# A change to a kernel

A Trainium2 kernel in raw Bass. Each change is traced through the code before it is run; then its result is given, and at the end why.

## The inputs

From the reference program:

~~~python
D_MODEL = 2048
BATCH = 1
SEQ = 512
DEPTH = 2
GRID_W = 64
HEAD_DIM = 128
A_HEADS = 8
A_KV_HEADS = 2
B_HEADS = 4
B_Q_LORA = 512
B_KV_LORA = 256
B_NOPE = 128
B_ROPE = 64
B_V = 128
C_HEADS = 4
WIN_ROWS = 8
WIN_COLS = 16
D_MIX = A_HEADS * HEAD_DIM + B_HEADS * B_V + C_HEADS * HEAD_DIM
Q_BLOCK = 128
ROPE_THETA = 10000.0
NORM_EPS = 1e-6
IN_SPLITS = (
    A_HEADS * HEAD_DIM,
    A_KV_HEADS * HEAD_DIM,
    A_KV_HEADS * HEAD_DIM,
    A_HEADS * HEAD_DIM,
    B_Q_LORA,
    B_KV_LORA,
    B_ROPE,
    B_HEADS * B_V,
    C_HEADS * HEAD_DIM,
    C_HEADS * HEAD_DIM,
    C_HEADS * HEAD_DIM,
    C_HEADS * HEAD_DIM,
)
D_IN = sum(IN_SPLITS)
D_MIX_2 = D_MODEL
EPS = 1e-6
SWA_HEAD_DIM = 64
SWA_HEADS = D_MIX_2 // 2 // SWA_HEAD_DIM
SWA_KV_HEADS = 4
SWA_GROUP = SWA_HEADS // SWA_KV_HEADS
SWA_WIDTH = SWA_HEADS * SWA_HEAD_DIM
SWA_KV_WIDTH = SWA_KV_HEADS * SWA_HEAD_DIM
WINDOW = 128
ROT_DIM = SWA_HEAD_DIM // 4
ROPE_THETA_2 = 500000.0
SG_GROUPS = 8
def setup_inputs(seed=0):
    out = dict(first_inputs(seed))
    for name, value in second_inputs(seed + 1).items():
        if name != "x":
            out[name + "_2"] = value
    return out
def setup_inputs(seed=0):
    import zlib
    import numpy as np
    out = dict(_drawn_inputs(seed))
    spreads = {}
    factors = {'b_mod_2': 4.894,
     'g_post_2': 4.7,
     'swa_sinks_2': 37.338,
     'sg_b_2': 4.845,
     'sg_ln_g_2': 8.0,
     'sg_ln_b_2': 47.18,
     'gla_b_gate_2': 6.691,
     'gla_norm_g_2': 5.774}
    for name, (base, spread) in spreads.items():
        noise = np.random.default_rng([zlib.crc32(name.encode()), seed]).standard_normal(out[name].shape)
        drawn = base * np.exp(spread * noise) if base else spread * noise
        out[name] = __import__('jax').numpy.asarray(drawn.astype(out[name].dtype))
    for name, factor in factors.items():
        out[name] = (out[name] * factor).astype(out[name].dtype)
    return out
~~~

## The kernel

This version passes the check below. Parts that the changes do not touch are left out, as marked.

~~~python
from contextlib import ExitStack
import numpy as np
import concourse.bass as bass
from concourse import mybir
F32 = mybir.dt.float32
F32R = mybir.dt.float32r
I32 = mybir.dt.int32
ALU = mybir.AluOpType
ACT = mybir.ActivationFunctionType
AX = mybir.AxisListType
P = 128
SEQ = 512
TT = SEQ // P
DM = 2048
KC = DM // P
PW = 512
ND = KC // 2
RS, RH = 2, 4
NOUT = DM // PW
NIN, NIN2 = 12, 11
NINS = NIN, NIN2
NP, NP2 = NIN + NOUT, NIN2 + NOUT
EPS = 1e-6
HD = 128
# ... lines 25 to 27 left out
DIN1 = 5952
# ... lines 29 to 35 stand in the diff
RPB_R, RPB_C = 15, 31
RPB_P = 2 * GRID_W - 1
GM = 14
MASKED = -1e30
S_H, S_KV, S_D, ROT = 16, 4, 64, 16
# ... lines 41 to 46 stand in the diff
GELU_A, GELU_B = 0.044715, 0.7978845608028654
class Count:
    def __init__(self, sem, per, credit=0):
        self.sem, self.per, self.credit = sem, per, credit
        self.made = 0
    def at(self, blk, l, n):
        return l * self.per[blk] + (self.credit + n + (2 * self.per[0] if blk else 0))
    def next(self):
        self.made += 1
        return self.sem
    def now(self, blk, l):
        return self.at(blk, l, self.made)
# ... lines 59 to 82 left out
    band = np.where((dist >= 0) & (dist < P), 0.0, -MASKED)
    band = band.astype(np.float32)
# ... lines 85 to 90 left out
        half = CHUNK >> (n + 1)
# ... lines 92 to 100 left out
def build(nc, io, only_first=False):
    with ExitStack() as ctx:
# ... lines 103 to 107 left out
        def sb(name, shape, dt=F32, at=None):
            size = int(np.prod(shape[1:])) * 4
            offset = place[0] if at is None else at
            t = nc.alloc_sbuf_tensor_at(name, shape, dt, offset=offset, align_bytes=4)
            if at is None:
                sb_at[name] = offset
                place[0] += size
                assert place[0] <= base + arena_bytes, (name, place[0] - base)
            return t
# ... lines 117 to 120 left out
        Y = sb("Y", [P, TT, DM])
# ... lines 122 to 130 left out
        ident = sb("ident", [P, P])
# ... lines 132 to 141 left out
        nmx = sb("nmx", [P, 4, 2])
        sm = sb("sm", [P, 4])
        ri = sb("ri", [P, 4, 2])
        wmod_at = sb_at["wmod"]
        band = sb("band", [P, 2 * P], at=wmod_at)
        sinks = sb("sinks", [P, S_H], at=wmod_at + 1024)
# ... lines 148 to 150 left out
        pos_f = sb("pos_f", [P, TT], at=wmod_at + 2128)
        freq = sb("freq", [P, ROT // 2], at=wmod_at + 2144)
        bias_c = sb("bias_c", [P, SG_G], at=wmod_at + 2176)
# ... lines 154 to 164 stand in the diff
            names = "abcd"[:len(shape)]
            v = of[:, first:first + size]
            if len(shape) == 1:
                return v
            return v.rearrange(f"p ({' '.join(names)}) -> p {' '.join(names)}",
                               **{n: s for n, s in zip(names, shape)})
        xs = view(0, TT, DM)
        probs = view(PP, 4, SEQ)
        probsT = view(PP + 2048, 4, SEQ)
        tanh_tmp = view(ZT, 2, PW)
        rpb_pad = view(ZV, RPB_P)
        bank = [ctx.enter_context(nc.psum_tensor(f"bank{i}", [P, 512], F32)) for i in range(8)]
        LIN, JOB, OUTB, SCORE, TURN = bank[0:4], bank[0:2], bank[2:4], bank[4:6], bank[6:8]
# ... lines 178 to 183 stand in the diff
        mod_dram = nc.dram_tensor("mod_rows", (2, 3 * DM), F32, kind="Internal").ap()
        x_dram = io["out"].rearrange("o (t p) d -> p (o t) d", p=P)
        x_in = io["x"].rearrange("o (t p) d -> p (o t) d", p=P)
        def sem(name):
            return ctx.enter_context(nc.semaphore(name))
        def count(name, per1, per2=None, credit=0):
            return Count(sem(name), (per1, per1 if per2 is None else per2), credit)
# ... lines 191 to 201 left out
        w_used = count("w_used", NP * (ND - 1), NP2 * (ND - 1), credit=RH - 1)
        lin_done = count("lin_done", NP * TT, NP2 * TT, credit=1)
        lin_free = [count(f"lin_free{t}", NP, NP2, credit=1) for t in range(TT)]
# ... lines 205 to 220 stand in the diff
        XS_READY, A_READY, BTM_READY, QPE_READY = 0, 8, 9, 10
# ... lines 222 to 261 left out
        dve_link = count("dve_link", DVE_LINKS1, DVE_LINKS2)
        aside = {}
        def apart(eng):
            if eng not in aside:
                aside[eng] = sem(f"aside{len(aside)}")
            eng.sem_inc(aside[eng], 1)
# ... lines 268 to 286 left out
        def tok(t):
            return slice(t * P, (t + 1) * P)
# ... lines 289 to 296 left out
        BR_A = dict(name="A", first=16, heads=A_H, scores=scores_a,
# ... lines 298 to 300 left out
        def turn_job(srcs, width, dst, scale=1.0):
            return ("turn", srcs, width, dst, scale)
        def mm_job(groups, n, dst, scale=1.0):
# ... lines 304 to 318 left out
        JOBS_B2 = [mm_job([(cqT[:, r, tok(t)], wuq_h[:, r, :, B_NOPE:]) for r in range(4)], B_H * B_ROPE,
# ... lines 320 to 324 left out
                  [mm_job([(ckvT[:, r, tok(t)], wukv_h[:, r, :, B_NOPE:]) for r in range(2)], SEQ, v_b[:, t, :])
                   for t in range(TT)]
        JOBS_B3 = [turn_job([qpe[:, t, h * B_ROPE:(h + 1) * B_ROPE] for t in range(TT)], B_ROPE, qpT[0:B_ROPE, h, :])
# ... lines 328 to 349 stand in the diff
        gelu_tmp = view(ZT, TT * PW)
        qk_g, vv_g = view(ZV, TT, 2, G_H * G_DK), view(ZK, TT, G_H * G_DV)
        gate_w, gate_b, gla_g = view(PP + 3136, 256), view(PP + 3392, 256), view(PP + 3648, G_DV)
# ... lines 353 to 371 left out
        JOBS_QC = [turn_job([qc_g[:, 2 * pr + i, tok(hp)] for i in range(2) for hp in range(2)], P,
                            qcT[:, 2 * pr:2 * pr + 2, :, :].rearrange("p t h n -> p (t h n)")) for pr in range(2)]
        @block.sync
        def _(sp):
# ... lines 376 to 463 left out
            with sp.Fori(0, 2) as l:
# ... lines 465 to 481 left out
                with sp.Fori(3, 7) as p:
                    for j in range(ND):
# ... lines 484 to 490 stand in the diff
                spread(ln_b, io["sg_ln_b_2"][one, :], sg_in)
# ... lines 492 to 516 left out
        def _(pe):
# ... lines 518 to 549 left out
            def job(blk, l, n, jb):
# ... lines 551 to 557 left out
                else:
                    for r, (lhs, rhs) in enumerate(parts):
                        mm = pe.matmul(JOB[n % 2][0:lhs.shape[-1], 0:width], lhs, rhs, start=(r == 0), stop=(r == len(parts) - 1))
                mm.then_inc(job_done.sem, 1)
            def score(blk, l, br, i):
                u = br["first"] + i
# ... lines 564 to 586 stand in the diff
                n = 4 * br["heads"]
# ... lines 588 to 596 left out
                pe.wait_ge(fin_done.sem, fin_done.at(blk, l, br["first"] + n))
# ... lines 598 to 616 left out
            with pe.Fori(0, 2) as l:
# ... lines 618 to 629 left out
                pe.wait_ge(job_ev.sem, job_ev.at(0, l, BR_C["j0"] + 8))
# ... lines 631 to 664 left out
                pe.wait_ge(job_ev.sem, job_ev.at(0, l, n))
                attention(0, l, BR_B)
                panel(0, l, NIN, src=Y, n0=KC)
# ... lines 668 to 673 stand in the diff
                    mm = pe.matmul(OUTB[n % 2][:, c:c + w], lhs, rhs, start=True, stop=True)
                mm.then_inc(ajob_done.sem, 1)
            def decay_sums(l, n, level, pr):
                ajob(l, n, [(gsum[:, level, :], la[:, 2 * pr + i, :], i * 256, 256) for i in range(2)])
            def level_turns(l, g, level, t):
# ... lines 679 to 683 left out
                for w in range(2):
                    for hp in range(2):
                        src = qk_g[:, t, w, tok(hp)] if level == LEVELS else qke[:, s % 2, t % 2, w, tok(hp)]
                        mm = pe.transpose(TURN[g % 2][:, tok(2 * w + hp)], src, ident[:, :])
                mm.then_inc(gt_done.sem, 1)
# ... lines 689 to 695 stand in the diff
                    for e in range(2):
                        half = slice(e * G_DK, (e + 1) * G_DK)
                        mm = pe.matmul(LEVEL[g % 2][e][:, tok(hp)], qkT[half, g % 2, 2 + hp, :], qkT[half, g % 2, hp, :],
# ... lines 699 to 705 stand in the diff
                pe.wait_ge(sg_in.sem, sg_in.at(1, l, 96))
                for pr in range(2):
                    pe.wait_ge(job_ev.sem, job_ev.at(1, l, n + 1 + pr + 1 - 2))
# ... lines 709 to 711 left out
                    mm.then_inc(job_done.sem, 1)
                pe.wait_ge(gla_in.sem, gla_in.at(1, l, 32))
                pe.wait_ge(prep.sem, prep.at(1, l, LA_READY + 1))
                for n_, (level, pr) in enumerate(((CUM, 0), (CUM, 1), (TAIL, 0), (TAIL, 1))):
                    decay_sums(l, n_, level, pr)
                ajob(l, 4, [(la[:, t, tok(hp)], gsum[:, CUM, CHUNK - 1:P:CHUNK], hp * 8 + 2 * t, 2)
# ... lines 718 to 728 stand in the diff
                            h = 2 * hp + e
                            mm = pe.matmul(JOB[c % 2][e * G_DK:(e + 1) * G_DK, tok(hp)],
                                           kt_g[half, t, h * G_DK:(h + 1) * G_DK], vv_g[half, t, tok(h)],
                                           start=True, stop=True)
                    mm.then_inc(job_done.sem, 1)
# ... lines 734 to 736 left out
                for g in range(len(order) + 1):
# ... lines 738 to 743 left out
                                decay_sums(l, 5 + k, k % LEVELS, k // LEVELS)
# ... lines 745 to 751 stand in the diff
                    apart(pe)
                    for h in range(G_H):
                        hp, e = h // 2, h % 2
# ... lines 755 to 762 left out
            with pe.Fori(0, 2) as l:
                pe.wait_ge(small_in.sem, small_in.at(1, l, 96))
                pe.wait_ge(lin_free[0].sem, lin_free[0].at(1, l, 0))
                job(1, l, 0, turn_job([rows[0:88, :]], P, None))
                pe.wait_ge(job_ev.sem, job_ev.at(1, l, 1))
                panel(1, l, 0, src=xs)
                apart(pe)
                with pe.Fori(1, 7) as p:
# ... lines 771 to 784 stand in the diff
                banks_free(l, NIN2, 1)
# ... lines 786 to 797 stand in the diff
                pe.wait_ge(prep.sem, prep.at(1, l, Y_READY + 1))
                panel(1, l, NIN2, src=Y, n0=KC)
# ... lines 800 to 803 left out
        def _(act):
# ... lines 805 to 826 left out
            def take_copy(dst, width=PW, blk=0):
                def go(l, p):
# ... lines 829 to 834 stand in the diff
                    for t in range(TT):
                        act.wait_ge(lin_done.sem, lin_done.at(blk, l, p * TT + t + 1))
                        if t >= 2:
                            act.wait_ge(lin_free[t - 2].sem, lin_free[t - 2].at(blk, l, p + 1))
                        act.activation(tanh_tmp[:, t % 2, :], LIN[t][:, :], ACT.Tanh, scale=0.5)\
                           .then_inc(tanh_done.sem, 1)
# ... lines 841 to 859 left out
                def go(k):
                    act.wait_ge(xp_done.sem, xp_done.at(blk, l, n0 + k + 1))
                    s = scale if isinstance(scale, float) else scale[:, k:k + 1]
                    act.activation(act_hi[:, k, :], XP[k % 4][:, :], ACT.Copy, scale=s).then_inc(xp_hi.sem, 1)
                return go
            def turned_mod(l):
                def go(k):
                    act.wait_ge(xp_done.sem, xp_done.at(1, l, k + 1))
                    act.wait_ge(xp_free.sem, xp_free.at(1, l, k + 1 - 2))
                    act.activation(turn_tmp[:, k % 2, :], XP[k % 4][:, :], ACT.Identity, scale=cols[:, k:k + 1],
                                   bias=cols[:, KC + k:KC + k + 1]).then_inc(xp_hi.sem, 1)
                return go
            def exp(blk, l, br, i):
                u = br["first"] + i
                act.wait_ge(max_done.sem, max_done.at(blk, l, u + 1))
                act.wait_ge(turn_done.sem, turn_done.at(blk, l, u + 1 - 4))
                kw = dict(bias=nmx[:, u % 4, 1:2])
                if br["name"] == "A":
# ... lines 878 to 894 stand in the diff
                for i in range(n + 2):
                    if i >= 2:
# ... lines 897 to 902 stand in the diff
                    act.wait_ge(sq_done.sem, sq_done.at(blk, l, TT + (p - NINS[blk]) * TT + t - 1))
                    act.wait_ge(lin_done.sem, lin_done.at(blk, l, p * TT + t + 1))
                    act.activation((mprod, macc)[t % 2][:, :], LIN[t][:, :], ACT.Square,
                                   accum_out=ss[:, bass.ds(TT + t * NOUT + p - NINS[blk], 1)]).then_inc(sq_done.sem, 1)
            act.sem_inc(exp_done.sem, exp_done.credit)
# ... lines 908 to 938 left out
            def sines(l):
                def go(j):
                    if j == 5:
                        act.wait_ge(angles_done.sem, angles_done.at(1, l, 1))
                        act.activation(rot[:, 1, :, :], rtmp[:, 2, :, :], ACT.Sin).then_inc(rot_done.sem, 1)
                        act.activation(rot[:, 0, :, :], rtmp[:, 3, :, :], ACT.Sin).then_inc(rot_done.sem, 1)
                return go
# ... lines 946 to 988 left out
            with act.Fori(0, 2) as l:
                square_sums(1, l)
# ... lines 991 to 1003 stand in the diff
                def cg_high(j):
                    if j == 3:
                        act.wait_ge(cg_in.sem, cg_in.at(1, l, 16))
                        act.activation(cgw_hi[:, :, :], cgw[:, :, :], ACT.Copy).then_inc(cg_hi.sem, 1)
# ... lines 1008 to 1017 left out
        def _(dve):
# ... lines 1019 to 1041 left out
            def take_copy(dst, width=PW, blk=0):
                def go(l, p):
# ... lines 1044 to 1049 stand in the diff
                    for t in range(TT):
                        dve.wait_ge(tanh_done.sem, tanh_done.at(blk, l, n(p) * TT + t + 1))
                        dve.scalar_tensor_tensor(out=Y[:, t, bass.ds(ycol(p), PW)], in0=tanh_tmp[:, t % 2, :], scalar=1.0,
                                                 in1=LIN[t][:, :], op0=ALU.add, op1=ALU.mult)\
                           .then_inc(lin_free[t].sem, 1)
# ... lines 1055 to 1081 left out
                def go(k):
                    dve.wait_ge(xp_hi.sem, xp_hi.at(blk, l, n0 + k + 1))
                    s = scale if isinstance(scale, float) else scale[:, k:k + 1]
                    dve.scalar_tensor_tensor(out=act_lo[:, k, :], in0=XP[k % 4][:, :], scalar=s,
                                             in1=act_hi[:, k, :].bitcast(F32), op0=ALU.mult, op1=ALU.subtract)\
                       .then_inc(xp_free.sem, 1)
                return go
            def turned_mod(l):
                def go(k):
                    dve.wait_ge(xp_hi.sem, xp_hi.at(1, l, k + 1))
                    dve.tensor_copy(act_hi[:, k, :], turn_tmp[:, k % 2, :]).then_inc(dve_link.next(), 1)
                    dve.wait_ge(dve_link.sem, dve_link.now(1, l))
                    dve.tensor_tensor(act_lo[:, k, :], turn_tmp[:, k % 2, :], act_hi[:, k, :].bitcast(F32), ALU.subtract)\
                       .then_inc(xp_free.sem, 1)
                return go
# ... lines 1097 to 1107 left out
            def row_max(blk, l, br, i):
# ... lines 1109 to 1112 left out
                if br["name"] == "C":
                    bias = g_c[:, h, 6 - 2 * t:14 - 2 * t, :].rearrange("p m k -> p (m k)")
                    apart(dve)
                    dve.tensor_tensor_reduce(s, s, bias, 1.0, 3.0e38, ALU.add, ALU.min, nm).then_inc(max_done.sem, 1)
                elif br["name"] == "A":
# ... lines 1118 to 1139 stand in the diff
                dve.scalar_tensor_tensor(out=y, in0=OUTB[u % 2][:, 0:dv], scalar=ri[:, u % 4, 0:1], in1=y,
                                         op0=ALU.mult, op1=ALU.mult).then_inc(fin_done.sem, 1)
            def attention(blk, l, br, early=None):
                n = 4 * br["heads"]
                for i in range(n + 3):
                    if early and i % 4 == 0 and i < n:
                        early(i // 4)
                    if i < n:
                        row_max(blk, l, br, i)
                    if i >= 3:
                        finish(blk, l, br, i - 3)
# ... lines 1151 to 1208 left out
                def go(j):
                    if j < 6:
                        a_sums(l, j - 2)
                    elif j == 6:
                        rsqrt(0, l, TT * (A_H + A_KV), HD)
                        dve.tensor_scalar(rsq[:, :, :], rs[:, 0:40].rearrange("p (t h) -> p t h", t=TT)[:, :, 0:A_H],
                                          SC_A, None, ALU.mult).then_inc(dve_link.next(), 1)
                    else:
                        a_rope(l, 0)
                return go
            def a_between2(l):
                def go(j):
                    if j < 5:
                        a_rope(l, j - 1)
# ... lines 1223 to 1299 left out
                dve.wait_ge(job_ev.sem, job_ev.at(0, l, BR_B["j0"] + 11))
# ... lines 1301 to 1323 left out
            def angles(l):
# ... lines 1325 to 1327 left out
                def go(j):
# ... lines 1329 to 1349 left out
                       .then_inc(dve_link.next(), 1)
# ... lines 1351 to 1356 stand in the diff
                dve.wait_ge(rot_done.sem, rot_done.at(1, l, 2))
# ... lines 1358 to 1392 left out
            def norm_between(l):
# ... lines 1394 to 1423 left out
                                done.then_inc(dve_link.next(), 1)
# ... lines 1425 to 1462 stand in the diff
                dve.wait_ge(soft_act.sem, soft_act.at(1, l, 2))
# ... lines 1464 to 1470 left out
                for n in range(2):
                    dve.wait_ge(ajob_ev.sem, ajob_ev.at(1, l, 2 + n + 1))
# ... lines 1473 to 1488 stand in the diff
                                                       scalar=decay[:, hp, c:c + 1], in1=JOB[c % 2][:, tok(hp)],
                                                       op0=ALU.mult, op1=ALU.add)
                        if hp == 0:
                            ins.then_inc(dve_link.next(), 1)
# ... lines 1493 to 1555 left out
            with dve.Fori(0, 2) as l:
# ... lines 1557 to 1561 left out
                dve.tensor_tensor(cols[:, 16:32], cols[:, 16:32], cols[:, 48:64], ALU.add).then_inc(dve_link.next(), 1)
                dve.tensor_scalar(bias_c[:, :], cols[:, 80:88], 0.5, None, ALU.mult).then_inc(dve_link.next(), 1)
                dve.wait_ge(dve_link.sem, dve_link.now(1, l))
                dve.scalar_tensor_tensor(out=cols[:, 0:16], in0=cols[:, 32:48], scalar=1.0, in1=cols[:, 0:16],
                                         op0=ALU.add, op1=ALU.mult).then_inc(dve_link.next(), 1)
# ... lines 1567 to 1589 stand in the diff
                panel(1, l, 10, take_copy(lambda t, p: vv_g[:, t, :], blk=1), between=norm_between(l))
                for t in range(TT):
                    dve.wait_ge(lin_free[t].sem, lin_free[t].at(1, l, NIN2))
# ... lines 1593 to 1671 left out
def kernel(**inputs):
# ... lines 1673 to 1677 left out
    band, freq, sums, masks = tables_2()
    arrays |= {"rope_a": rope_a, "rope_b": rope_b, "near_mask": near, "band": band, "freq": freq,
               "gla_sums": sums, "gla_masks": masks}
    io = {name: nc.dram_tensor(f"in_{name}", a.shape, mybir.dt.from_np(a.dtype), kind="ExternalInput").ap()
          for name, a in arrays.items()}
    io["out"] = nc.dram_tensor("out_0", (1, SEQ, DM), F32, kind="ExternalOutput").ap()
# ... lines 1684 to 1686 left out
~~~

## The check

Each version is built for the chip and then run in the instruction-level simulator with its race detector on. The run must end, and the outputs must be finite and agree with the reference within bounds. A version can fail by a data race, a semaphore race, a deadlock, NaN or inf, wrong values, a read of memory that it has not written, or a refusal by the build. The simulator fills memory that was never written with NaN and refuses most reads of bytes that still belong to an earlier tile.

## Change 1, to the kernel above

~~~diff
--- before.py
+++ after.py
@@ -29,7 +29,7 @@
 A_Q0, B_CQ0, B_CKV0, B_G0, C_Q0 = 0, 2560, 3072, 3392, 3904
 B_CKV_W = B_KV + B_ROPE
 LEAD = 2
-DVE_LINKS1, DVE_LINKS2 = 236, 334
+DVE_LINKS1, DVE_LINKS2 = 236, 302
 SC_A, SC_B, SC_C = HD ** -0.5, (B_NOPE + B_ROPE) ** -0.5, HD ** -0.5
 Y_B, Y_C = 1024, 1536
 UNITS = 64
@@ -41,6 +41,7 @@
 S_SC = S_D ** -0.5
 SG_G, SG_C = 8, 64
 G_H, G_DK, G_DV, G_RANK, CHUNK = 4, 64, 128, 16, 64
+PAIRS = S_H // 2 * TT
 LEVELS = 6
 CUM, TAIL = LEVELS, LEVELS + 1
 SU0, CG0, Z0 = 1536, 3584, 3600
@@ -154,11 +155,10 @@
         bnst = sb("bnst", [P, TT, 6], at=wmod_at + 2208)
         mv = sb("mv", [P, TT, 2], at=wmod_at + 2304)
         decay = sb("decay", [P, 2, 8], at=wmod_at + 2336)
-        es = sb("es", [P, 4], at=wmod_at + 2400)
+        sums_s = sb("sums_s", [P, 4, 2], at=wmod_at + 2400)
         cgw = sb("cgw", [P, KC, G_RANK], at=wmod_at + 2432)
         cgw_hi = sb("cgw_hi", [P, KC, G_RANK], F32R, at=sb_at["mprod"])
         cgw_lo = sb("cgw_lo", [P, KC, G_RANK], F32R, at=sb_at["mprod"] + 4 * KC * G_RANK)
-        den = sb("den", [P, 4], at=wmod_at + 2416)
         PP, ZQ, ZT, ZK, ZV = 0, 4096, 8192, 10240, 12288
         def view(first, *shape, of=zone):
             size = int(np.prod(shape))
@@ -178,6 +178,7 @@
         PAST = [bank[0:2], bank[6:8]]
         LEVEL = [bank[4:6], bank[0:2]]
         XP = bank[4:8]
+        PAIR_SCORE, PAIR_TURN, PAIR_OUT, PAIR_JOB = [bank[2:4], bank[4:6]], bank[6:8], bank[1], bank[0]
         MSUM = bank[7]
         rpb_dram = nc.dram_tensor("rpb_pad", (2 * C_H * RPB_R, RPB_P), F32, kind="Internal").ap()
         g_dram = nc.dram_tensor("rpb_tiles", (2, P, C_H, GM, GRID_W), F32, kind="Internal").ap()
@@ -205,16 +206,16 @@
         xp_done = count("xp_done", 2 * KC)
         xp_hi = count("xp_hi", 2 * KC)
         xp_free = count("xp_free", 2 * KC, credit=4)
-        J1, J2 = 46, 39
+        J1, J2 = 46, 29
         job_done = count("job_done", J1, J2)
         job_ev = count("job_ev", J1, J2, credit=2)
-        score_done = count("score_done", UNITS)
-        max_done = count("max_done", UNITS)
-        exp_done = count("exp_done", UNITS, credit=2)
-        turn_done = count("turn_done", UNITS, credit=4)
-        pt_done = count("pt_done", UNITS, credit=2)
-        pv_done = count("pv_done", UNITS, credit=4)
-        fin_done = count("fin_done", UNITS, credit=2)
+        score_done = count("score_done", UNITS, PAIRS)
+        max_done = count("max_done", UNITS, 2 * PAIRS)
+        exp_done = count("exp_done", UNITS, PAIRS, credit=2)
+        turn_done = count("turn_done", UNITS, PAIRS, credit=4)
+        pt_done = count("pt_done", UNITS, PAIRS, credit=2)
+        pv_done = count("pv_done", UNITS, PAIRS, credit=4)
+        fin_done = count("fin_done", UNITS, PAIRS, credit=2)
         sq_done = count("sq_done", TT + TT * NOUT, TT + TT * NOUT)
         tanh_done = count("tanh_done", 16, 16)
         prep = count("prep", 15, 18, credit=TT)
@@ -328,22 +329,20 @@
                    for h in range(B_H)]
         assert 1 + len(JOBS_C + JOBS_AK + JOBS_AQ + JOBS_B1 + JOBS_B2 + JOBS_B3) == J1
         q_s, kv_s = view(ZQ, TT, S_H * S_D), view(ZV, TT, 2 * S_KV * S_D)
-        qT_s, kT_s = view(ZT, 4, SEQ), view(ZK, S_KV, SEQ)
+        def by_pairs(ap):
+            return ap.rearrange("p (r g d) -> p g r d", r=4, g=2)
         def keys_of(n):
             return [n] if n == 0 else [n - 1, n]
-        def scores_s(h, n):
-            ks = keys_of(n)
-            return [(qT_s[0:S_D, h % 4, tok(n)], kT_s[0:S_D, h // 4, ks[0] * P:(ks[-1] + 1) * P])]
-        BR_S = dict(name="S", first=0, heads=S_H, scores=scores_s, y=0, j0=1, blk=1,
-                    v=lambda h, kt: kv_s[:, kt, (S_KV + h // 4) * S_D:(S_KV + h // 4 + 1) * S_D])
-        def tiles_of(br, i):
-            return keys_of(i % 4) if br["name"] == "S" else list(range(TT))
-        def dv_of(br):
-            return S_D if br["name"] == "S" else HD
-        JOBS_SK = [turn_job([kv_s[:, t, g * S_D:(g + 1) * S_D] for t in range(TT)], S_D, kT_s[0:S_D, g, :])
-                   for g in range(S_KV)]
-        JOBS_SQ = [turn_job([q_s[:, t, h * S_D:(h + 1) * S_D] for t in range(TT)], S_D, qT_s[0:S_D, h % 4, :], -S_SC)
-                   for h in range(S_H)]
+        qT_p, kT_p = view(ZT, 4, SEQ), view(ZK, 2, SEQ)
+        probs_p, probsT_p = view(PP, 3, 2, 2 * P + 4), view(PP + 2048, 4, SEQ)
+        SINK = 2 * P
+        J_KT, J_QT = 1, 3
+        def pair_heads(hp):
+            return 8 * (hp // 4) + hp % 4, 8 * (hp // 4) + 4 + hp % 4
+        def turned_pair(n):
+            if n < J_QT:
+                return kv_s, n - J_KT, kT_p[:, n - J_KT, :]
+            return q_s, n - J_QT, qT_p[:, (n - J_QT) % 4, :]
         u_g, v_g = view(ZQ, TT, PW), view(ZQ + 2048, TT, PW)
         sg_wt, sg_wT = view(PP, SG_G, P), view(PP + 1024, SG_G, P)
         ln_g, ln_b = view(PP + 2048, PW), view(PP + 2560, PW)
@@ -484,7 +483,7 @@
                         double(1, l, p, j, io["w_in_2"], (p - 3) * PW + Z0)
                 for j in range(ND):
                     double(1, l, 7, j, io["w_in_2"], SU0)
-                sp.wait_ge(fin_done.sem, fin_done.at(1, l, UNITS))
+                sp.wait_ge(fin_done.sem, fin_done.at(1, l, PAIRS))
                 apart(sp)
                 sp.dma_start(sg_wt, io["sg_w_2"][one].rearrange("o g t s -> t (o g) s")).then_inc(sg_in.sem, 16)
                 spread(ln_g, io["sg_ln_g_2"][one, :], sg_in)
@@ -564,23 +563,23 @@
                 pe.wait_ge(exp_done.sem, exp_done.at(blk, l, u + 1 - 2))
                 parts = br["scores"](i // 4, i % 4)
                 for r, (lhs, rhs) in enumerate(parts):
-                    mm = pe.matmul(SCORE[u % 2][:, 0:P * len(tiles_of(br, i))], lhs, rhs, start=(r == 0),
+                    mm = pe.matmul(SCORE[u % 2][:, 0:P * len(range(TT))], lhs, rhs, start=(r == 0),
                                    stop=(r == len(parts) - 1))
                 mm.then_inc(score_done.sem, 1)
             def turn(blk, l, br, i):
                 u = br["first"] + i
                 pe.wait_ge(exp_done.sem, exp_done.at(blk, l, u + 1))
                 pe.wait_ge(pt_done.sem, pt_done.at(blk, l, u + 1 - 2))
-                for kt in range(len(tiles_of(br, i))):
+                for kt in range(len(range(TT))):
                     mm = pe.transpose(TURN[u % 2][:, tok(kt)], probs[:, u % 4, tok(kt)], ident[:, :])
                 mm.then_inc(turn_done.sem, 1)
             def pv(blk, l, br, i):
                 u = br["first"] + i
                 pe.wait_ge(pt_done.sem, pt_done.at(blk, l, u + 1))
                 pe.wait_ge(fin_done.sem, fin_done.at(blk, l, u + 1 - 2))
-                tiles = tiles_of(br, i)
+                tiles = range(TT)
                 for n, kt in enumerate(tiles):
-                    mm = pe.matmul(OUTB[u % 2][:, 0:dv_of(br)], probsT[:, u % 4, tok(n)], br["v"](i // 4, kt),
+                    mm = pe.matmul(OUTB[u % 2][:, 0:HD], probsT[:, u % 4, tok(n)], br["v"](i // 4, kt),
                                    start=(n == 0), stop=(n == len(tiles) - 1))
                 mm.then_inc(pv_done.sem, 1)
             def attention(blk, l, br, early=None):
@@ -668,6 +667,59 @@
                 apart(pe)
                 with pe.Fori(NIN + 1, NP) as p:
                     panel(0, l, p)
+            def pair_job(l, n):
+                x, c, _ = turned_pair(n)
+                pe.wait_ge(job_ev.sem, job_ev.at(1, l, n))
+                apart(pe)
+                for t in range(TT):
+                    mm = pe.transpose(PAIR_JOB[:, tok(t)], x[:, t, tok(c)], ident[:, :])
+                mm.then_inc(job_done.sem, 1)
+            def pair_score(l, i):
+                hp, n = i // 4, i % 4
+                ks = keys_of(n)
+                w = P * len(ks)
+                pe.wait_ge(exp_done.sem, exp_done.at(1, l, i + 1 - 2))
+                for e in range(2):
+                    half = slice(e * S_D, (e + 1) * S_D)
+                    mm = pe.matmul(PAIR_SCORE[i % 2][e][:, SINK - w:SINK], qT_p[half, hp % 4, tok(n)],
+                                   kT_p[half, hp // 4, ks[0] * P:(ks[-1] + 1) * P], start=True, stop=True)
+                mm.then_inc(score_done.sem, 1)
+            def pair_turn(l, i):
+                nk = len(keys_of(i % 4))
+                pe.wait_ge(exp_done.sem, exp_done.at(1, l, i + 1))
+                pe.wait_ge(pt_done.sem, pt_done.at(1, l, i + 1 - 2))
+                for e in range(2):
+                    for x in range(nk):
+                        c = SINK - (nk - x) * P
+                        mm = pe.transpose(PAIR_TURN[i % 2][:, tok(e * nk + x)], probs_p[:, i % 3, e, c:c + P], ident[:, :])
+                mm.then_inc(turn_done.sem, 1)
+            def pair_pv(l, i):
+                ks = keys_of(i % 4)
+                pe.wait_ge(pt_done.sem, pt_done.at(1, l, i + 1))
+                pe.wait_ge(fin_done.sem, fin_done.at(1, l, i + 1 - 4))
+                for e, h in enumerate(pair_heads(i // 4)):
+                    v = (S_KV + h // 4) * S_D
+                    c = i % 4 * P + e * S_D
+                    for x, kt in enumerate(ks):
+                        mm = pe.matmul(PAIR_OUT[:, c:c + S_D], probsT_p[:, i % 4, tok(e * len(ks) + x)], kv_s[:, kt, v:v + S_D],
+                                       start=(x == 0), stop=(x == len(ks) - 1))
+                mm.then_inc(pv_done.sem, 1)
+            def swa(l):
+                for n in range(J_KT, J_QT + 1):
+                    pair_job(l, n)
+                for i in range(PAIRS + 3):
+                    if i % 4 == 0 and i < PAIRS:
+                        hp = i // 4
+                        if hp + 1 < S_H // 2:
+                            pair_job(l, J_QT + hp + 1)
+                        pe.wait_ge(job_ev.sem, job_ev.at(1, l, J_QT + hp + 1))
+                    if i < PAIRS:
+                        pair_score(l, i)
+                    if 2 <= i < PAIRS + 2:
+                        pair_turn(l, i - 2)
+                    if i >= 3:
+                        pair_pv(l, i - 3)
+                pe.wait_ge(fin_done.sem, fin_done.at(1, l, PAIRS))
             def ajob(l, n, parts):
                 pe.wait_ge(ajob_ev.sem, ajob_ev.at(1, l, n + 1 - 2))
                 for lhs, rhs, c, w in parts:
@@ -689,7 +741,7 @@
             def level_scores(l, g):
                 pe.wait_ge(gte_done.sem, gte_done.at(1, l, g + 1))
                 if g == 1:
-                    pe.wait_ge(job_ev.sem, job_ev.at(1, l, 39))
+                    pe.wait_ge(job_ev.sem, job_ev.at(1, l, 29))
                 if g >= 2:
                     pe.wait_ge(gm_done.sem, gm_done.at(1, l, g + 1 - 2))
                 for hp in range(2):
@@ -699,7 +751,7 @@
                                        start=True, stop=True)
                 mm.then_inc(gs_done.sem, 1)
             def gla(l):
-                n = 27
+                n = 17
                 pe.wait_ge(cg_lo.sem, cg_lo.at(1, l, 1))
                 job(1, l, n, JOB_CG)
                 pe.wait_ge(job_ev.sem, job_ev.at(1, l, n + 1))
@@ -718,11 +770,11 @@
                             for hp in range(2) for t in range(TT)])
                 for pr in range(2):
                     pe.wait_ge(prep.sem, prep.at(1, l, QC_READY + pr + 1))
-                    job(1, l, 30 + pr, JOBS_QC[pr])
+                    job(1, l, 20 + pr, JOBS_QC[pr])
                 pe.wait_ge(ge_done.sem, ge_done.at(1, l, 2))
                 for c in range(7):
                     t, half = c // 2, slice(c % 2 * CHUNK, (c % 2 + 1) * CHUNK)
-                    pe.wait_ge(job_ev.sem, job_ev.at(1, l, 32 + c + 1 - 2))
+                    pe.wait_ge(job_ev.sem, job_ev.at(1, l, 22 + c + 1 - 2))
                     apart(pe)
                     for hp in range(2):
                         for e in range(2):
@@ -745,7 +797,7 @@
                     if g >= 1:
                         level_scores(l, g - 1)
                 pe.wait_ge(ga_done.sem, ga_done.at(1, l, 24))
-                pe.wait_ge(job_ev.sem, job_ev.at(1, l, 39))
+                pe.wait_ge(job_ev.sem, job_ev.at(1, l, 29))
                 for t in range(TT):
                     if t >= 2:
                         pe.wait_ge(go_free.sem, go_free.at(1, l, t + 1 - 2))
@@ -771,14 +823,7 @@
                     panel(1, l, p)
                 banks_free(l, 7, 1)
                 pe.wait_ge(prep.sem, prep.at(1, l, S_READY + 1))
-                j0 = BR_S["j0"]
-                for n, jb in enumerate(JOBS_SK + JOBS_SQ[0:1]):
-                    job(1, l, j0 + n, jb)
-                def next_queries2(h):
-                    if h + 1 < S_H:
-                        job(1, l, j0 + 5 + h, JOBS_SQ[h + 1])
-                    pe.wait_ge(job_ev.sem, job_ev.at(1, l, j0 + 5 + h))
-                attention(1, l, BR_S, next_queries2)
+                swa(l)
                 apart(pe)
                 with pe.Fori(7, 11) as p:
                     panel(1, l, p)
@@ -786,12 +831,12 @@
                 pe.wait_ge(gla_in.sem, gla_in.at(1, l, 32))
                 pe.wait_ge(prep.sem, prep.at(1, l, SG_READY + 1))
                 for n in range(2):
-                    job(1, l, 21 + n, turn_job([sg_wt[:, 4 * n + i, :] for i in range(4)], P, None))
+                    job(1, l, 11 + n, turn_job([sg_wt[:, 4 * n + i, :] for i in range(4)], P, None))
                 for n in range(4):
-                    pe.wait_ge(job_ev.sem, job_ev.at(1, l, max(23, 23 + n + 1 - 2)))
+                    pe.wait_ge(job_ev.sem, job_ev.at(1, l, max(13, 13 + n + 1 - 2)))
                     for i in range(2):
                         g = 2 * n + i
-                        mm = pe.matmul(JOB[(23 + n) % 2][:, i * 256:(i + 1) * 256], sg_wT[:, g, :],
+                        mm = pe.matmul(JOB[(13 + n) % 2][:, i * 256:(i + 1) * 256], sg_wT[:, g, :],
                                        v_g[:, :, g * SG_C:(g + 1) * SG_C], start=True, stop=True)
                     mm.then_inc(job_done.sem, 1)
                 gla(l)
@@ -829,6 +874,14 @@
                     for t in (0, 2):
                         act.wait_ge(lin_done.sem, lin_done.at(blk, l, p * TT + t + 1))
                         act.activation(dst(t, p), LIN[t][:, 0:width], ACT.Copy).then_inc(lin_free[t].sem, 1)
+                return go
+            def take_queries(panel_of):
+                def go(l, p):
+                    for t in (0, 2):
+                        act.wait_ge(lin_done.sem, lin_done.at(1, l, p * TT + t + 1))
+                        act.activation(by_pairs(q_s[:, t, panel_of * PW:(panel_of + 1) * PW]),
+                                       LIN[t][:, :].rearrange("p (g r d) -> p g r d", g=2, r=4), ACT.Copy)\
+                           .then_inc(lin_free[t].sem, 1)
                 return go
             def take_tanh(blk=0):
                 def go(l, p):
@@ -878,17 +931,14 @@
                     kw["scale"] = rsq[:, i % 4, i // 4:i // 4 + 1]
                 elif br["name"] != "B":
                     kw["scale"] = -1.0
-                w = P * len(tiles_of(br, i))
+                w = P * len(range(TT))
                 act.activation(probs[:, u % 4, 0:w], SCORE[u % 2][:, 0:w], ACT.Exp, accum_out=sm[:, u % 4:u % 4 + 1], **kw)\
                    .then_inc(exp_done.sem, 1)
-                if br["name"] == "S":
-                    act.activation(es[:, u % 4:u % 4 + 1], sinks[:, i // 4:i // 4 + 1], ACT.Exp, bias=nmx[:, u % 4, 1:2],
-                                   scale=-1.0)
             def take_turn(blk, l, br, i):
                 u = br["first"] + i
                 act.wait_ge(turn_done.sem, turn_done.at(blk, l, u + 1))
                 act.wait_ge(pv_done.sem, pv_done.at(blk, l, u + 1 - 4))
-                w = P * len(tiles_of(br, i))
+                w = P * len(range(TT))
                 act.activation(probsT[:, u % 4, 0:w], TURN[u % 2][:, 0:w], ACT.Copy).then_inc(pt_done.sem, 1)
             def attention(blk, l, br):
                 n = 4 * br["heads"]
@@ -897,6 +947,26 @@
                         take_turn(blk, l, br, i - 2)
                     if i < n:
                         exp(blk, l, br, i)
+            def pair_exp(l, i):
+                w = P * len(keys_of(i % 4))
+                act.wait_ge(turn_done.sem, turn_done.at(1, l, i + 1 - 3))
+                for e in range(2):
+                    act.wait_ge(max_done.sem, max_done.at(1, l, 2 * i + e + 1))
+                    ins = act.activation(probs_p[:, i % 3, e, SINK - w:SINK + 1], PAIR_SCORE[i % 2][e][:, SINK - w:SINK + 1],
+                                         ACT.Exp, bias=nmx[:, i % 4, e:e + 1], scale=-1.0,
+                                         accum_out=sums_s[:, i % 4, e:e + 1])
+                ins.then_inc(exp_done.sem, 1)
+            def pair_turned(l, i):
+                w = 2 * P * len(keys_of(i % 4))
+                act.wait_ge(turn_done.sem, turn_done.at(1, l, i + 1))
+                act.wait_ge(pv_done.sem, pv_done.at(1, l, i + 1 - 4))
+                act.activation(probsT_p[:, i % 4, 0:w], PAIR_TURN[i % 2][:, 0:w], ACT.Copy).then_inc(pt_done.sem, 1)
+            def swa(l):
+                for i in range(PAIRS + 2):
+                    if i >= 2:
+                        pair_turned(l, i - 2)
+                    if i < PAIRS:
+                        pair_exp(l, i)
             def out_panel(blk, l, p, after, turned=None):
                 panel(blk, l, p, None, after=after, turned=turned)
                 for t in range(TT):
@@ -991,13 +1061,13 @@
                 for j in range(LEAD):
                     split_hi(1, l, 0, j)
                 act.wait_ge(prep.sem, prep.at(1, l, XS_READY + 1))
-                panel(1, l, 0, take_copy(lambda t, p: q_s[:, t, 0:PW], blk=1), turned=turned_mod(l))
-                panel(1, l, 1, take_copy(lambda t, p: q_s[:, t, PW:2 * PW], blk=1), between=sines(l))
+                panel(1, l, 0, take_queries(0), turned=turned_mod(l))
+                panel(1, l, 1, take_queries(1), between=sines(l))
                 panel(1, l, 2, take_copy(lambda t, p: kv_s[:, t, :], blk=1))
                 with act.Fori(3, 7) as p:
                     panel(1, l, p, take_tanh(1))
                 act.wait_ge(sink_in.sem, sink_in.at(1, l, 16))
-                attention(1, l, BR_S)
+                swa(l)
                 with act.Fori(7, 9) as p:
                     panel(1, l, p, take_copy(lambda t, p: zone[:, bass.ds(ZQ + (p - 7) * 2048 + t * PW, PW)], blk=1))
                 panel(1, l, 9, take_copy(lambda t, p: view(ZV, TT, PW)[:, t, :], blk=1), between=gelu_between(l))
@@ -1044,6 +1114,13 @@
                     for t in (1, 3):
                         dve.wait_ge(lin_done.sem, lin_done.at(blk, l, p * TT + t + 1))
                         dve.tensor_copy(dst(t, p), LIN[t][:, 0:width]).then_inc(lin_free[t].sem, 1)
+                return go
+            def take_queries(panel_of):
+                def go(l, p):
+                    for t in (1, 3):
+                        dve.wait_ge(lin_done.sem, lin_done.at(1, l, p * TT + t + 1))
+                        dve.tensor_copy(by_pairs(q_s[:, t, panel_of * PW:(panel_of + 1) * PW]),
+                                        LIN[t][:, :].rearrange("p (g r d) -> p g r d", g=2, r=4)).then_inc(lin_free[t].sem, 1)
                 return go
             def take_gate(ycol, n, blk=0):
                 def go(l, p):
@@ -1118,22 +1195,13 @@
                     dve.tensor_reduce(m, s, AX.X, ALU.max, negate=True).then_inc(dve_link.next(), 1)
                     dve.wait_ge(dve_link.sem, dve_link.now(blk, l))
                     dve.tensor_tensor(nm, m, rsq[:, t, h:h + 1], ALU.mult).then_inc(max_done.sem, 1)
-                elif br["name"] == "S":
-                    w = P * len(tiles_of(br, i))
-                    apart(dve)
-                    dve.tensor_tensor_reduce(s[:, 0:w], s[:, 0:w], band[:, 2 * P - w:2 * P], 1.0, sinks[:, h:h + 1],
-                                             ALU.add, ALU.min, nm).then_inc(max_done.sem, 1)
                 else:
                     dve.tensor_reduce(nm, s, AX.X, ALU.max, negate=True).then_inc(max_done.sem, 1)
             def finish(blk, l, br, i):
                 u = br["first"] + i
                 h, t = i // 4, i % 4
                 dve.wait_ge(pv_done.sem, pv_done.at(blk, l, u + 1))
-                total, dv = sm[:, u % 4:u % 4 + 1], dv_of(br)
-                if br["name"] == "S":
-                    total = den[:, u % 4:u % 4 + 1]
-                    dve.tensor_tensor(total, sm[:, u % 4:u % 4 + 1], es[:, u % 4:u % 4 + 1], ALU.add).then_inc(dve_link.next(), 1)
-                    dve.wait_ge(dve_link.sem, dve_link.now(blk, l))
+                total, dv = sm[:, u % 4:u % 4 + 1], HD
                 dve.reciprocal(ri[:, u % 4, 0:1], total).then_inc(dve_link.next(), 1)
                 dve.wait_ge(dve_link.sem, dve_link.now(blk, l))
                 y = Y[:, t, br["y"] + h * dv:br["y"] + (h + 1) * dv]
@@ -1351,6 +1419,48 @@
                     dve.wait_ge(dve_link.sem, dve_link.now(1, l))
                     dve.tensor_scalar(cosine, prod, -1.0, np.pi / 2, ALU.mult, ALU.add).then_inc(angles_done.sem, 1)
                 return go
+            def pair_job(l, n):
+                _, _, dst = turned_pair(n)
+                dve.wait_ge(job_done.sem, job_done.at(1, l, n + 1))
+                if n < J_QT:
+                    dve.tensor_copy(dst, PAIR_JOB[:, :]).then_inc(job_ev.sem, 1)
+                else:
+                    dve.tensor_scalar(dst, PAIR_JOB[:, :], -S_SC, None, ALU.mult).then_inc(job_ev.sem, 1)
+            def pair_max(l, i):
+                n, w = i % 4, P * len(keys_of(i % 4))
+                dve.wait_ge(score_done.sem, score_done.at(1, l, i + 1))
+                for e, h in enumerate(pair_heads(i // 4)):
+                    s = PAIR_SCORE[i % 2][e]
+                    if n < 2:
+                        dve.tensor_copy(s[:, SINK:SINK + 1], sinks[:, h:h + 1]).then_inc(dve_link.next(), 1)
+                    apart(dve)
+                    dve.tensor_tensor_reduce(s[:, SINK - w:SINK], s[:, SINK - w:SINK], band[:, SINK - w:SINK], 1.0,
+                                             sinks[:, h:h + 1], ALU.add, ALU.min, nmx[:, i % 4, e:e + 1])\
+                       .then_inc(max_done.sem, 1)
+            def pair_finish(l, i):
+                n = i % 4
+                dve.wait_ge(pv_done.sem, pv_done.at(1, l, i + 1))
+                dve.reciprocal(ri[:, i % 4, :], sums_s[:, i % 4, :]).then_inc(dve_link.next(), 1)
+                dve.wait_ge(dve_link.sem, dve_link.now(1, l))
+                for e, h in enumerate(pair_heads(i // 4)):
+                    y = Y[:, n, h * S_D:(h + 1) * S_D]
+                    c = i % 4 * P + e * S_D
+                    ins = dve.scalar_tensor_tensor(out=y, in0=PAIR_OUT[:, c:c + S_D], scalar=ri[:, i % 4, e:e + 1], in1=y,
+                                                   op0=ALU.mult, op1=ALU.mult)
+                    if e == 0:
+                        ins.then_inc(dve_link.next(), 1)
+                    else:
+                        ins.then_inc(fin_done.sem, 1)
+            def swa(l):
+                for n in range(J_KT, J_QT + 1):
+                    pair_job(l, n)
+                for i in range(PAIRS + 3):
+                    if i % 4 == 0 and i // 4 + 1 < S_H // 2:
+                        pair_job(l, J_QT + i // 4 + 1)
+                    if i < PAIRS:
+                        pair_max(l, i)
+                    if i >= 3:
+                        pair_finish(l, i - 3)
             def swa_rope(l):
                 for t in range(TT):
                     dve.wait_ge(lin_free[t].sem, lin_free[t].at(1, l, 3))
@@ -1425,38 +1535,38 @@
                 return go
             def spatial(l):
                 for n in range(2):
-                    dve.wait_ge(job_done.sem, job_done.at(1, l, 21 + n + 1))
+                    dve.wait_ge(job_done.sem, job_done.at(1, l, 11 + n + 1))
                     dve.scalar_tensor_tensor(out=sg_wT[:, 4 * n:4 * n + 4, :],
-                                             in0=JOB[(21 + n) % 2][:, :].rearrange("p (g t) -> p g t", g=4), scalar=0.5,
+                                             in0=JOB[(11 + n) % 2][:, :].rearrange("p (g t) -> p g t", g=4), scalar=0.5,
                                              in1=gmasks[:, LEVELS + 1, :].unsqueeze(1).broadcast_to([P, 4, P]),
                                              op0=ALU.mult, op1=ALU.mult).then_inc(job_ev.sem, 1)
                 for n in range(4):
-                    dve.wait_ge(job_done.sem, job_done.at(1, l, 23 + n + 1))
+                    dve.wait_ge(job_done.sem, job_done.at(1, l, 13 + n + 1))
                     for i in range(2):
                         g = 2 * n + i
                         tmp = view(PP + (n % 2) * PW + i * 256, TT, SG_C)
-                        src = JOB[(23 + n) % 2][:, i * 256:(i + 1) * 256].rearrange("p (t c) -> p t c", t=TT)
+                        src = JOB[(13 + n) % 2][:, i * 256:(i + 1) * 256].rearrange("p (t c) -> p t c", t=TT)
                         ins = dve.scalar_tensor_tensor(out=tmp, in0=src, scalar=bias_c[:, g:g + 1],
                                                        in1=u_g[:, :, g * SG_C:(g + 1) * SG_C], op0=ALU.add, op1=ALU.mult)
                         if i == 1:
                             ins.then_inc(job_ev.sem, 1)
                         else:
                             ins.then_inc(dve_link.next(), 1)
-                    dve.wait_ge(job_ev.sem, job_ev.at(1, l, 23 + n + 1))
+                    dve.wait_ge(job_ev.sem, job_ev.at(1, l, 13 + n + 1))
                     dve.wait_ge(dve_link.sem, dve_link.now(1, l))
                     for i in range(2):
                         g = 2 * n + i
                         y = Y[:, :, Y_B + g * SG_C:Y_B + (g + 1) * SG_C]
                         dve.tensor_tensor(y, y, view(PP + (n % 2) * PW + i * 256, TT, SG_C), ALU.mult).then_inc(dve_link.next(), 1)
             def gla(l):
-                dve.wait_ge(job_done.sem, job_done.at(1, l, 28))
+                dve.wait_ge(job_done.sem, job_done.at(1, l, 18))
                 dve.tensor_copy(cgT[0:G_RANK, :], JOB[1][0:G_RANK, :]).then_inc(job_ev.sem, 1)
                 for pr in range(2):
-                    dve.wait_ge(job_done.sem, job_done.at(1, l, 28 + pr + 1))
+                    dve.wait_ge(job_done.sem, job_done.at(1, l, 18 + pr + 1))
                     dve.tensor_tensor(lg[:, pr * 512:(pr + 1) * 512].rearrange("p (t n) -> p t n", t=2),
                                       JOB[pr % 2][:, :].rearrange("p (t n) -> p t n", t=2),
                                       over(gate_b, 2), ALU.add).then_inc(job_ev.sem, 1)
-                dve.wait_ge(job_ev.sem, job_ev.at(1, l, 30))
+                dve.wait_ge(job_ev.sem, job_ev.at(1, l, 20))
                 dve.scalar_tensor_tensor(out=soft, in0=lg, scalar=-1.0, in1=lg, op0=ALU.mult, op1=ALU.min)\
                    .then_inc(soft_dve.sem, 1)
                 dve.tensor_scalar(qk_g[:, :, 0, :], qk_g[:, :, 0, :], G_DK ** -0.5, None, ALU.mult).then_inc(dve_link.next(), 1)
@@ -1473,16 +1583,16 @@
                     dve.tensor_tensor(kt_g[:, 2 * n:2 * n + 2, :], qk_g[:, 2 * n:2 * n + 2, 1, :], eg[:, n % 2, :, :],
                                       ALU.mult).then_inc(ge_done.sem, 1)
                 for pr in range(2):
-                    take_job(1, l, 30 + pr, JOBS_QC[pr])
+                    take_job(1, l, 20 + pr, JOBS_QC[pr])
                 dve.wait_ge(ajob_ev.sem, ajob_ev.at(1, l, 5))
                 dve.memset(state[:, 0, :, :], 0.0).then_inc(dve_link.next(), 1)
                 for c in range(7):
-                    dve.wait_ge(job_done.sem, job_done.at(1, l, 32 + c + 1))
+                    dve.wait_ge(job_done.sem, job_done.at(1, l, 22 + c + 1))
                     if c == 0:
                         dve.tensor_copy(state[:, 1, :, :], JOB[0][:, 0:256].rearrange("p (h v) -> p h v", h=2))\
                            .then_inc(job_ev.sem, 1)
                         continue
-                    dve.wait_ge(job_ev.sem, job_ev.at(1, l, 32 + c))
+                    dve.wait_ge(job_ev.sem, job_ev.at(1, l, 22 + c))
                     dve.wait_ge(dve_link.sem, dve_link.now(1, l))
                     for hp in range(2):
                         ins = dve.scalar_tensor_tensor(out=state[:, c + 1, hp, :], in0=state[:, c, hp, :],
@@ -1567,23 +1677,17 @@
                 normalise(1, l)
                 for j in range(LEAD):
                     split_lo(1, l, 0, j)
-                panel(1, l, 0, take_copy(lambda t, p: q_s[:, t, 0:PW], blk=1), turned=turned_mod(l))
-                panel(1, l, 1, take_copy(lambda t, p: q_s[:, t, PW:2 * PW], blk=1), between=angles(l))
+                panel(1, l, 0, take_queries(0), turned=turned_mod(l))
+                panel(1, l, 1, take_queries(1), between=angles(l))
                 panel(1, l, 2, take_copy(lambda t, p: kv_s[:, t, :], blk=1))
                 dve.wait_ge(x_saved.sem, x_saved.at(1, l, 16 * TT))
                 panel(1, l, 3, take_gate(lambda p: 0, lambda p: 0, 1), between=lambda j: swa_rope(l) if j == 4 else None)
                 with dve.Fori(4, 7) as p:
                     panel(1, l, p, take_gate(lambda p: (p - 3) * PW, lambda p: p - 3, 1))
-                j0 = BR_S["j0"]
                 dve.wait_ge(sink_in.sem, sink_in.at(1, l, 16))
                 dve.tensor_scalar(sinks[:, :], sinks[:, :], -1.0, None, ALU.mult).then_inc(dve_link.next(), 1)
                 dve.wait_ge(dve_link.sem, dve_link.now(1, l))
-                for n, jb in enumerate(JOBS_SK + JOBS_SQ[0:1]):
-                    take_job(1, l, j0 + n, jb)
-                def next_queries2(h):
-                    if h + 1 < S_H:
-                        take_job(1, l, j0 + 5 + h, JOBS_SQ[h + 1])
-                attention(1, l, BR_S, next_queries2)
+                swa(l)
                 with dve.Fori(7, 9) as p:
                     panel(1, l, p, take_copy(lambda t, p: zone[:, bass.ds(ZQ + (p - 7) * 2048 + t * PW, PW)], blk=1))
                 panel(1, l, 9, take_copy(lambda t, p: view(ZV, TT, PW)[:, t, :], blk=1), between=gelu_between(l))
~~~

### Trace

**Step 1. The diff in order.**
- Constants: `DVE_LINKS2` 334 to 302, `PAIRS` = 32, `J2` 39 to 29. Block-1 counts become 32, and `max_done` becomes 64.
- SBUF: `es` and `den` go; `sums_s` [P,4,2] sits at wmod+2400.
- PSUM: scores take banks 2-3 and 4-5, turns 6-7, all outputs bank 1, jobs bank 0.
- Views: `qT_p`, `kT_p`, `probs_p` (3 slots), `probsT_p` (4 slots). `BR_S` and its jobs go.
- sp waits for `PAIRS`. Block-0 attention uses `range(TT)` and `HD`.
- PE gains `pair_job`, `pair_score`, `pair_turn`, `pair_pv`, `swa`. Later job numbers drop by 10.
- ACT and DVE gain `take_queries` and pair versions. The sink enters as PSUM column 256.

**Step 2. Counts.** Jobs are 0; keys 1-2; queries 3-10; spatial 11-12 and 13-16; GLA 17, 18-19, 20-21, 22-28. That is 29 = `J2`. A shift by 10 keeps the parity of `JOB[n % 2]`: `JOB[1]` still serves 17, and `JOB[pr % 2]` still serves 18 and 19. Old attention links were 64 × 2 = 128. New ones are 32 sink copies (8 pairs × 2 units × 2 heads), 32 reciprocals and 32 first products, 96 in all. 334 − 128 + 96 = 302, so the constant holds. `max_done` gets 2 × 32 = 64.

**Step 3. Space.** `sums_s` is 32 bytes, 2400 to 2432, where `cgw` starts. `probs_p` is 3·2·260 = 1560 words, below 2048. `probsT_p` covers 2048 to 4096. `qT_p` is 8192-10240, `kT_p` 10240-11264 and `kv_s` starts at 12288. These do not overlap. `qT_p` reuses `tanh_tmp`, which DVE itself finished reading in panels 3-6.

**Step 4. Is the head order kept?** In `take_queries` the source is (g r d) and the destination (r g d). Tile hp therefore holds heads 8(hp//4)+hp%4 and that plus 4, as `pair_heads` says. hp=5 gives heads 9 and 13, whose KV heads are 2 and 3; `kT_p[half, 1]` holds 2 and 3. The values use `h // 4`. The products write `Y` at `h * S_D`. The body of `swa_rope` is mostly left out; a rotation that is the same for every head is unaffected by the permutation.

**Step 5. Is the sink arithmetic right?** Queries carry −S_SC and `sinks` is negated once. The min over scores, band and sink is −max. Exp with scale −1 gives exp(score−max), and column 256 gives exp(sink−max), summed by `accum_out`. For n=0, w=128 and columns 128..256 are read. Column 256 is written at n=0 in set 0 and n=1 in set 1. Units n=2 and n=3 reuse it, because matmul and reduction stop at 256. All bytes are written before use.

**Step 6. Score banks.** `pair_score(i)` waits for exp through i−2, the last user of its set. DVE on head 1 and ACT on head 0 use different banks; ACT head 1 waits for `2 * i + e + 1`. The sink copy precedes the reduction whose `max_done` ACT awaits, and VectorE's queue is FIFO. The two row halves, partitions 0-63 and 64-127, write separate banks, as the Trainium skill's PSUM page requires for row tiles. Operands start together at 0 or 64, and the operands are fp32.

**Step 7. SBUF slots.** `exp(i)` waits `turn_done.at(1, l, i + 1 - 3)`: units through i−3, so `probs_p[i % 3]` is free. `pair_turned(i)` waits for pv through i−4. `sums_s[i % 4]` is rewritten after max(i), which DVE issues after finish(i−4). `nmx[i % 4]` was last read by exp(i−4), which is covered. `qT_p` slot (hp+1)%4 was last used by pair hp−3, long finished.

**Step 8. Can the loops lock?** Trip i=0: jobs 1, 2, 3, then 4, score 0; DVE takes the same jobs, then max 0; ACT exp 0. Trip i=4: PE job 5 needs job 4 evacuated, done at DVE's trip 0. DVE trip 3 ends with finish(0), needing pv(0) from PE trip 3, which precedes. Trip 16: score 16 needs exp 14, turn 14 needs pt through 12, pv 13 needs pt 13, which ACT issues before exp 15. Trip 34: only pv 31 and finish 31 remain. No cycle.

**Step 9. Output bank.** `pair_pv(i)` waits `fin_done.at(1, l, i + 1 - 4)`; with the credit inside `at`, that means finishes through i−4. It writes `PAIR_OUT[:, c:c + S_D]` with c = i%4·128+64e, always bank 1. `pair_finish(i-1)` reads bank 1 at the neighbouring slot. Does another wait order them? Take i=5. At PE trip 8: job 6 needs job 5's `job_ev`, which DVE gave in trip 4. Score 8 needs exp 6, hence max 6, hence DVE work through finish(2). Turn 6 needs exp 6 and pt 4. Pv 5 needs pt 5, which ACT gives at its trip 7 before exp 7; ACT has then passed exp 6, so again only finish(2) is implied. Finish(4) is the last thing in DVE trip 7 and waits only `pv_done` of unit 4.

So PE can write columns 128..255 while DVE reads columns 0..127 of bank 1, on all 128 partitions. Byte ranges are disjoint and the slots of one unit are safe. The removed code had `OUTB[u % 2]` with a wait of `u + 1 - 2`, which put neighbouring units in different banks and closed exactly this.

**Step 10. Does disjointness excuse it?** The Trainium skill's PSUM page says TensorE writes and VectorE reads on one bank and quadrant at once collide even at disjoint columns; hardware does not arbitrate. Start flags do not add a fault: each group finishes before the next start clears bits, and clearing leaves data. The hazard is purely the bank.

**Step 11. Remaining places.** `PAIR_JOB` is one bank too, but `pair_job(n)` waits `job_ev.at(1, l, n)`, meaning evacuation of n−1, so PE and DVE alternate. `PAIR_TURN` alternates with pt through i−2. After `swa`, PE waits for all 32 finishes before panel 7 writes banks 0-3. `view(PP...)` loads by sp wait for the same 32.

**Step 12. Weighing.** Arithmetic, counts, slots and deadlock all close. One fault remains: PE's `pair_pv(i)` against DVE's `pair_finish(i-1)` and `pair_finish(i-2)` in bank 1, unordered in steady state. It is the first fault met, in the first `swa`. Whether it is reported depends on the detector treating unordered or overlapping same-bank accesses as a conflict; the printed lines do not settle that. The forecast is a PSUM bank conflict, with real doubt in favour of a pass.

Verdict before the run: it fails with a data race (chance of passing: 42 in 100).

### Result

The version failed with a data race.

~~~text
PsumBankConflict: PSUM bank conflict (core 0): DVE READ(bank1) and the earlier PE WRITE(bank1) both use PSUM bank 1, partitions 0-31, and nothing orders them: the earlier instruction is PE instruction #9394 and engine DVE is only synchronized with PE instructions through #9380.
Prior Instruction I-7146 :  PE Matmult out=[dt.float32@bank1_set+192:[[512, 128], [1, 64]]] in=[dt.float32@zone_56_set+13120:[[14336, 128], [1, 64]], dt.float32@zone_56_set+2944:[[14336, 128], [1, 128]]] start_tensor_calc=False stop_tensor_calc=True tile_size=(128, 128) tile_position=(0, 0)  update:S[pv_done]++1
Current Instruction I-16402 : DVE TensorScalarPtr wait:S[dve_link]>=R[DVE_tmp_16399] out=[dt.float32@Y_52_set:[[8192, 128], [1, 64]]] in=[dt.float32@bank1_set:[[512, 128], [1, 64]], dt.float32@ri_74_set:[[8, 128], [1, 1]], dt.float32@Y_52_set:[[8192, 128], [1, 64]]] op0=AluOpType.mult reverse0=False op1=AluOpType.mult reverse1=False apply_transpose=False is_tensor_scalar_addr=False is_scalar_tensor_tensor=True is_tensor_tensor_scan=False negate_second_output=False  update:S[dve_link]++1
~~~

## Trying a fix

Step 9 found it. PE #9394, at bank1+192, is the unit 1, head 1 write of `pair_pv`; DVE reads unit 0, head 0 at bank1. DVE's knowledge stops at PE #9380. With one output bank, `pair_pv(i)` must await finish i-1, not i-4.

~~~diff
--- before.py
+++ after.py
@@ -697,5 +697,5 @@
                 ks = keys_of(i % 4)
                 pe.wait_ge(pt_done.sem, pt_done.at(1, l, i + 1))
-                pe.wait_ge(fin_done.sem, fin_done.at(1, l, i + 1 - 4))
+                pe.wait_ge(fin_done.sem, fin_done.at(1, l, i))
                 for e, h in enumerate(pair_heads(i // 4)):
                     v = (S_KV + h // 4) * S_D
~~~

PE now starts unit i in bank 1 only after finishes through i-1, and each finish waits for its own `pv_done`, so the two alternate. Finish i-1 stands in DVE trip i+2 and needs only PE work through trip i+2, before `pair_pv(i)` in trip i+3, so no lock arises. Counts and space stay as they were. The remaining risk is a hidden fault, such as the reused sink column 256 after later matmul starts; a pass is likelier. Chance of passing: 85 in 100.

The patched version passed the check.

The run confirms that waiting for finishes through i-1 clears the conflict and that the loops end; the sink column which the forecast doubted passed too. The patched version was not run on a chip. The patch cures the fault. It gives up the overlap of `pair_pv(i)` with `pair_finish(i-1)`, so the four column slots no longer buy any. The pair code already uses all eight banks, so a second output bank would have to be taken from its scores, turns or jobs.

## Why change 1 failed

The rule that decides the case is in the Trainium skill's PSUM page: two engines may not use one bank and quadrant at once, even at disjoint columns. Before the change `OUTB[u % 2]` put neighbouring units in two banks, and the wait of `u + 1 - 2` ordered the units that shared one.

A run on a chip could come out wrong: the page states that hardware does not arbitrate, raises `PSUM_COLLISION` and mostly returns wrong data to colliding readers. Not run on a chip.

The trace in hindsight. The forecast was right, and for the real cause. Steps 9 and 10 decided it, and they hold: the first followed `fin_done` for unit 5 and found only finish(2) implied while finish(4) could still read the bank, and the second supplied the rule for disjoint columns.

Step 12 left open whether the detector objects to unordered use of one bank; the message settles that it does. Step 4 rested on the left-out body of `swa_rope`; the patched version passes with the same head order, which supports it in the simulator. The pass likewise supports the counts of step 2 and the sink column of step 5.

To carry over. When per-unit outputs move from alternating PSUM banks into column slots of one bank, check that each TensorE write is ordered, directly or through other waits, after the VectorE read of every earlier unit in that bank and quadrant, not merely of the unit that used the same columns.
